# Engine issue order for the whole kernel, and the slot at which the attention probabilities are split into high and low parts

A Trainium2 kernel in Tile, reviewed for correctness before it was run.

## The reference

~~~python
import jax, jax.numpy as jnp
from jax import lax
import numpy as np
D_MODEL = 2048
BATCH = 1
SEQ = 512
DEPTH = 2
N_MIXERS = 4
HEAD_DIM = 128
N_HEADS = D_MODEL // HEAD_DIM
N_KV_HEADS = 4
GROUP = N_HEADS // N_KV_HEADS
INNER = N_HEADS * HEAD_DIM
KV_WIDTH = N_KV_HEADS * HEAD_DIM
IDX_HEADS = 16
IDX_DIM = 64
DSA_TOPK = 256
MOBA_BLOCK = 256
MOBA_TOPK = 3
RET_HEADS = 8
RET_QK_DIM = D_MODEL // RET_HEADS
RET_V_DIM = 2 * RET_QK_DIM
RET_INNER = RET_HEADS * RET_V_DIM
RET_CHUNK = 128
Q_BLOCK = 128
ROPE_THETA = 10000.0
EPS = 1e-6
NEG = -1e30
A_WIDTHS = (INNER, KV_WIDTH, KV_WIDTH, INNER, IDX_HEADS * IDX_DIM, IDX_DIM, IDX_HEADS)
B_WIDTHS = (INNER, KV_WIDTH, KV_WIDTH, INNER)
C_WIDTHS = (RET_HEADS * RET_QK_DIM, RET_HEADS * RET_QK_DIM, RET_INNER, RET_INNER)
D_WIDTHS = (INNER, INNER, INNER, INNER, N_HEADS)
kernel_name = "hybrid_dsa_moba_retnet_fox_trunk"
def n_layers_of(m):
    return len(range(m, DEPTH, N_MIXERS))
def split_cols(z, widths):
    cuts = [int(c) for c in np.cumsum(widths)[:-1]]
    return jnp.split(z, cuts, axis=-1)
def rms_norm(x, g):
    xf = x.astype(jnp.float32)
    y = xf * lax.rsqrt(jnp.mean(xf * xf, axis=-1, keepdims=True) + EPS)
    return (y * g.astype(jnp.float32)).astype(x.dtype)
def rope(x, pos):
    d = x.shape[-1]
    inv = ROPE_THETA ** (-jnp.arange(0, d, 2, dtype=jnp.float32) / d)
    ang = pos.astype(jnp.float32)[:, None] * inv[None, :]
    cos = jnp.cos(ang)[None, :, None, :]
    sin = jnp.sin(ang)[None, :, None, :]
    x1, x2 = jnp.split(x.astype(jnp.float32), 2, axis=-1)
    return jnp.concatenate([x1 * cos - x2 * sin, x1 * sin + x2 * cos], axis=-1).astype(x.dtype)
def sweep_query_blocks(fn, T):
    starts = jnp.arange(T // Q_BLOCK, dtype=jnp.int32) * Q_BLOCK
    out = lax.map(fn, starts)
    _, B, _, w = out.shape
    return jnp.swapaxes(out, 0, 1).reshape(B, T, w)
def batched_gather(src, idx):
    return jax.vmap(lambda s, i: s[i])(src, idx)
def dsa_mixer(h, w_in, q_g, k_g, w_out):
    B, T, _ = h.shape
    pos = jnp.arange(T, dtype=jnp.int32)
    q, k, v, gate, qi, ki, wi = split_cols(h @ w_in, A_WIDTHS)
    q = rope(rms_norm(q.reshape(B, T, N_HEADS, HEAD_DIM), q_g), pos)
    k = rope(rms_norm(k.reshape(B, T, N_KV_HEADS, HEAD_DIM), k_g), pos)
    v = v.reshape(B, T, N_KV_HEADS, HEAD_DIM)
    qi = rope(qi.reshape(B, T, IDX_HEADS, IDX_DIM), pos).astype(jnp.float32)
    ki = rope(ki.reshape(B, T, 1, IDX_DIM), pos)[:, :, 0].astype(jnp.float32)
    wi = wi.astype(jnp.float32) * IDX_HEADS ** -0.5
    n_keep = min(DSA_TOPK, T // 4)
    scale = HEAD_DIM ** -0.5
    def block(start):
        tq = start + jnp.arange(Q_BLOCK, dtype=jnp.int32)
        qib = lax.dynamic_slice_in_dim(qi, start, Q_BLOCK, axis=1)
        wib = lax.dynamic_slice_in_dim(wi, start, Q_BLOCK, axis=1)
        rel = jax.nn.relu(jnp.einsum('bqhd,bsd->bqhs', qib, ki) * IDX_DIM ** -0.5)
        score = jnp.einsum('bqh,bqhs->bqs', wib, rel)
        causal = pos[None, :] <= tq[:, None]
        score = jnp.where(causal[None], score, NEG)
        _, sel = lax.top_k(score, n_keep)
        valid = sel <= tq[None, :, None]
        k_sel = batched_gather(k, sel)
        v_sel = batched_gather(v, sel)
        qb = lax.dynamic_slice_in_dim(q, start, Q_BLOCK, axis=1).reshape(B, Q_BLOCK, N_KV_HEADS, GROUP, HEAD_DIM)
        logits = jnp.einsum('bqgrd,bqkgd->bqgrk', qb, k_sel).astype(jnp.float32) * scale
        logits = jnp.where(valid[:, :, None, None, :], logits, NEG)
        p = jax.nn.softmax(logits, axis=-1).astype(v.dtype)
        o = jnp.einsum('bqgrk,bqkgd->bqgrd', p, v_sel)
        return o.reshape(B, Q_BLOCK, INNER)
    o = sweep_query_blocks(block, T)
    return (jax.nn.silu(gate) * o) @ w_out
def moba_mixer(h, w_in, q_g, k_g, w_out):
    B, T, _ = h.shape
    pos = jnp.arange(T, dtype=jnp.int32)
    q, k, v, gate = split_cols(h @ w_in, B_WIDTHS)
    q = rope(rms_norm(q.reshape(B, T, N_HEADS, HEAD_DIM), q_g), pos)
    k = rope(rms_norm(k.reshape(B, T, N_KV_HEADS, HEAD_DIM), k_g), pos)
    v = v.reshape(B, T, N_KV_HEADS, HEAD_DIM)
    n_blocks = -(-T // MOBA_BLOCK)
    pad = n_blocks * MOBA_BLOCK - T
    kb = jnp.pad(k, ((0, 0), (0, pad), (0, 0), (0, 0))).reshape(B, n_blocks, MOBA_BLOCK, N_KV_HEADS, HEAD_DIM)
    vb = jnp.pad(v, ((0, 0), (0, pad), (0, 0), (0, 0))).reshape(B, n_blocks, MOBA_BLOCK, N_KV_HEADS, HEAD_DIM)
    k_mean = jnp.mean(kb.astype(jnp.float32), axis=2)
    kbt = kb.transpose(0, 3, 1, 2, 4)
    vbt = vb.transpose(0, 3, 1, 2, 4)
    n_sel = min(MOBA_TOPK, n_blocks - 1)
    gather2 = jax.vmap(jax.vmap(lambda s, i: s[i]))
    scale = HEAD_DIM ** -0.5
    def block(start):
        tq = start + jnp.arange(Q_BLOCK, dtype=jnp.int32)
        own = start // MOBA_BLOCK
        qb = lax.dynamic_slice_in_dim(q, start, Q_BLOCK, axis=1).reshape(B, Q_BLOCK, N_KV_HEADS, GROUP, HEAD_DIM)
        k_own = lax.dynamic_index_in_dim(kb, own, axis=1, keepdims=False)
        v_own = lax.dynamic_index_in_dim(vb, own, axis=1, keepdims=False)
        own_pos = own * MOBA_BLOCK + jnp.arange(MOBA_BLOCK, dtype=jnp.int32)
        l_own = jnp.einsum('bqgrd,bsgd->bqgrs', qb, k_own).astype(jnp.float32) * scale
        l_own = jnp.where((own_pos[None, :] <= tq[:, None])[None, :, None, None, :], l_own, NEG)
        if n_sel == 0:
            p = jax.nn.softmax(l_own, axis=-1).astype(v.dtype)
            o = jnp.einsum('bqgrs,bsgd->bqgrd', p, v_own)
        else:
            gscore = jnp.einsum('bqgrd,bngd->bqgn', qb.astype(jnp.float32), k_mean)
            past = jnp.arange(n_blocks, dtype=jnp.int32) < own
            gscore = jnp.where(past, gscore, NEG)
            _, sel = lax.top_k(gscore, n_sel)
            valid = sel < own
            sel_t = jnp.swapaxes(sel, 1, 2)
            k_sel = gather2(kbt, sel_t)
            v_sel = gather2(vbt, sel_t)
            l_sel = jnp.einsum('bqgrd,bgqnsd->bqgrns', qb, k_sel).astype(jnp.float32) * scale
            l_sel = jnp.where(valid[:, :, :, None, :, None], l_sel, NEG)
            n_k = n_sel * MOBA_BLOCK
            logits = jnp.concatenate([l_sel.reshape(B, Q_BLOCK, N_KV_HEADS, GROUP, n_k), l_own], axis=-1)
            p = jax.nn.softmax(logits, axis=-1).astype(v.dtype)
            p_sel = p[..., :n_k].reshape(B, Q_BLOCK, N_KV_HEADS, GROUP, n_sel, MOBA_BLOCK)
            p_own = p[..., n_k:]
            o = (jnp.einsum('bqgrns,bgqnsd->bqgrd', p_sel, v_sel)
                 + jnp.einsum('bqgrs,bsgd->bqgrd', p_own, v_own))
        return o.reshape(B, Q_BLOCK, INNER)
    o = sweep_query_blocks(block, T)
    return (jax.nn.silu(gate) * o) @ w_out
def retention_mixer(h, w_in, gn_g, w_out):
    B, T, _ = h.shape
    pos = jnp.arange(T, dtype=jnp.int32)
    q, k, v, gate = split_cols(h @ w_in, C_WIDTHS)
    q = rope(q.reshape(B, T, RET_HEADS, RET_QK_DIM), pos).astype(jnp.float32)
    k = rope(k.reshape(B, T, RET_HEADS, RET_QK_DIM), pos).astype(jnp.float32) * RET_QK_DIM ** -0.5
    v = v.reshape(B, T, RET_HEADS, RET_V_DIM).astype(jnp.float32)
    log_gamma = jnp.log(1.0 - 2.0 ** (-5.0 - jnp.arange(RET_HEADS, dtype=jnp.float32)))
    i = jnp.arange(RET_CHUNK, dtype=jnp.float32)
    diff = i[:, None] - i[None, :]
    decay_mask = jnp.where(diff >= 0, jnp.exp(jnp.maximum(diff, 0.0)[None] * log_gamma[:, None, None]), 0.0)
    q_decay = jnp.exp((i[:, None] + 1.0) * log_gamma[None, :])
    k_decay = jnp.exp((RET_CHUNK - 1.0 - i[:, None]) * log_gamma[None, :])
    chunk_decay = jnp.exp(RET_CHUNK * log_gamma)
    n_chunks = T // RET_CHUNK
    def to_chunks(a):
        return jnp.swapaxes(a.reshape(B, n_chunks, RET_CHUNK, *a.shape[2:]), 0, 1)
    def step(state, inp):
        qc, kc, vc = inp
        inner = jnp.einsum('bihd,bjhd->bhij', qc, kc) * decay_mask[None]
        o = (jnp.einsum('bhij,bjhv->bihv', inner, vc)
             + jnp.einsum('bihd,bhdv->bihv', qc * q_decay[None, :, :, None], state))
        state = (state * chunk_decay[None, :, None, None]
                 + jnp.einsum('bjhd,bjhv->bhdv', kc * k_decay[None, :, :, None], vc))
        return state, o
    s0 = jnp.zeros((B, RET_HEADS, RET_QK_DIM, RET_V_DIM), jnp.float32)
    _, o = lax.scan(step, s0, (to_chunks(q), to_chunks(k), to_chunks(v)))
    o = jnp.swapaxes(o, 0, 1).reshape(B, T, RET_HEADS, RET_V_DIM)
    mu = jnp.mean(o, axis=-1, keepdims=True)
    var = jnp.mean(jnp.square(o - mu), axis=-1, keepdims=True)
    o = ((o - mu) * lax.rsqrt(var + EPS)).reshape(B, T, RET_INNER) * gn_g.astype(jnp.float32)
    return (jax.nn.silu(gate) * o.astype(h.dtype)) @ w_out
def fox_mixer(h, w_in, f_bias, q_g, k_g, w_out):
    B, T, _ = h.shape
    pos = jnp.arange(T, dtype=jnp.int32)
    q, k, v, gate, f_logit = split_cols(h @ w_in, D_WIDTHS)
    q = rms_norm(q.reshape(B, T, N_HEADS, HEAD_DIM), q_g)
    k = rms_norm(k.reshape(B, T, N_HEADS, HEAD_DIM), k_g)
    v = v.reshape(B, T, N_HEADS, HEAD_DIM)
    log_f = jax.nn.log_sigmoid((f_logit + f_bias).astype(jnp.float32))
    cum_t = jnp.swapaxes(lax.cumsum(log_f, axis=1), 1, 2)
    scale = HEAD_DIM ** -0.5
    def block(start):
        tq = start + jnp.arange(Q_BLOCK, dtype=jnp.int32)
        qb = lax.dynamic_slice_in_dim(q, start, Q_BLOCK, axis=1)
        cq = lax.dynamic_slice_in_dim(cum_t, start, Q_BLOCK, axis=2)
        logits = (jnp.einsum('bqhd,bshd->bhqs', qb, k).astype(jnp.float32) * scale
                  + cq[..., None] - cum_t[:, :, None, :])
        logits = jnp.where((pos[None, :] <= tq[:, None])[None, None], logits, NEG)
        p = jax.nn.softmax(logits, axis=-1).astype(v.dtype)
        o = jnp.einsum('bhqs,bshd->bqhd', p, v)
        return o.reshape(B, Q_BLOCK, INNER)
    o = sweep_query_blocks(block, T)
    return (jax.nn.silu(gate) * o) @ w_out
def setup_inputs(seed: int = 0) -> dict:
    key = jax.random.key(seed)
    ks = jax.random.split(key, 21)
    nA, nB, nC, nD = (n_layers_of(m) for m in range(N_MIXERS))
    def dense(k, shape, fan_in):
        return jax.random.normal(k, shape, jnp.float32) * fan_in ** -0.5
    def gain(k, shape):
        return 1.0 + 0.02 * jax.random.normal(k, shape, jnp.float32)
    return {
        'x': jax.random.normal(ks[0], (BATCH, SEQ, D_MODEL), jnp.float32),
        'a_norm': gain(ks[1], (nA, D_MODEL)),
        'a_w_in': dense(ks[2], (nA, D_MODEL, sum(A_WIDTHS)), D_MODEL),
        'a_q_norm': gain(ks[3], (nA, HEAD_DIM)),
        'a_k_norm': gain(ks[4], (nA, HEAD_DIM)),
        'a_w_out': dense(ks[5], (nA, INNER, D_MODEL), INNER),
        'b_norm': gain(ks[6], (nB, D_MODEL)),
        'b_w_in': dense(ks[7], (nB, D_MODEL, sum(B_WIDTHS)), D_MODEL),
        'b_q_norm': gain(ks[8], (nB, HEAD_DIM)),
        'b_k_norm': gain(ks[9], (nB, HEAD_DIM)),
        'b_w_out': dense(ks[10], (nB, INNER, D_MODEL), INNER),
        'c_norm': gain(ks[11], (nC, D_MODEL)),
        'c_w_in': dense(ks[12], (nC, D_MODEL, sum(C_WIDTHS)), D_MODEL),
        'c_gn': gain(ks[13], (nC, RET_INNER)),
        'c_w_out': dense(ks[14], (nC, RET_INNER, D_MODEL), RET_INNER),
        'd_norm': gain(ks[15], (nD, D_MODEL)),
        'd_w_in': dense(ks[16], (nD, D_MODEL, sum(D_WIDTHS)), D_MODEL),
        'd_f_bias': jax.random.uniform(ks[17], (nD, N_HEADS), jnp.float32, minval=1.0, maxval=4.0),
        'd_q_norm': gain(ks[18], (nD, HEAD_DIM)),
        'd_k_norm': gain(ks[19], (nD, HEAD_DIM)),
        'd_w_out': dense(ks[20], (nD, INNER, D_MODEL), INNER),
    }
def reference(x, a_norm, a_w_in, a_q_norm, a_k_norm, a_w_out,
              b_norm, b_w_in, b_q_norm, b_k_norm, b_w_out,
              c_norm, c_w_in, c_gn, c_w_out,
              d_norm, d_w_in, d_f_bias, d_q_norm, d_k_norm, d_w_out):
    h = x
    for i in range(DEPTH):
        m = i % N_MIXERS
        j = i // N_MIXERS
        if m == 0:
            h = h + dsa_mixer(rms_norm(h, a_norm[j]), a_w_in[j], a_q_norm[j], a_k_norm[j], a_w_out[j])
        elif m == 1:
            h = h + moba_mixer(rms_norm(h, b_norm[j]), b_w_in[j], b_q_norm[j], b_k_norm[j], b_w_out[j])
        elif m == 2:
            h = h + retention_mixer(rms_norm(h, c_norm[j]), c_w_in[j], c_gn[j], c_w_out[j])
        else:
            h = h + fox_mixer(rms_norm(h, d_norm[j]), d_w_in[j], d_f_bias[j], d_q_norm[j], d_k_norm[j], d_w_out[j])
    return h
_drawn_inputs = setup_inputs
def setup_inputs(seed=0):
    import zlib
    import numpy as np
    out = dict(_drawn_inputs(seed))
    spreads = {}
    factors = {'a_norm': 4.894,
     'a_q_norm': 8.0,
     'a_k_norm': 8.0,
     'b_norm': 8.0,
     'b_q_norm': 8.0,
     'b_k_norm': 8.0}
    for name, (base, spread) in spreads.items():
        noise = np.random.default_rng([zlib.crc32(name.encode()), seed]).standard_normal(out[name].shape)
        drawn = base * np.exp(spread * noise) if base else spread * noise
        out[name] = __import__('jax').numpy.asarray(drawn.astype(out[name].dtype))
    for name, factor in factors.items():
        out[name] = (out[name] * factor).astype(out[name].dtype)
    return out
~~~

## The kernel before

This version passed the check below.

~~~python
from contextlib import ExitStack
from types import SimpleNamespace
import numpy as np
import concourse.bass as bass
import concourse.tile as tile
from concourse import mybir
from concourse.masks import make_identity
F32 = mybir.dt.float32
F32R = mybir.dt.float32r
BF = mybir.dt.bfloat16
AF = mybir.ActivationFunctionType
OP = mybir.AluOpType
PSUM = bass.MemoryType.PSUM
DRAM = bass.MemoryType.DRAM
P = 128
T = 512
D = 2048
KT = D // P
NQ = T // P
HEADS = 16
GROUP = 4
IDXH = 16
KEEP = 128
EPS = 1e-6
NEG = -1e30
GONE = -3e38
BASE = {1: 0, 0: 2, 2: 3, 3: 6}
QOFF = {qt: b * P for qt, b in BASE.items()}
BANK = {3: (0, 0), 2: (1, 0), 0: (1, 384), 1: (2, 0)}
BLK = 32
class Tile:
    def __init__(self, name, src, X, done, cols=P, t0=0, single=False):
        self.name, self.src, self.X, self.done, self.cols, self.t0 = name, src, X, done, cols, t0
        self.single = single
        self.raw = [None] * 4
        self.cut = [None] * 4
        self.z = None
class Paced:
    def __init__(self, engine, per_column):
        self.engine, self.per_column, self.until = engine, per_column, 0.0
    def __getattr__(self, name):
        f = getattr(self.engine, name)
        def issue(out, *args, **kw):
            n = int(np.prod(out.shape[1:])) if name != "max" else int(np.prod(args[0].shape[1:]))
            self.until += 0.07 + self.per_column * n
            return f(out, *args, **kw)
        return issue
    def slot(self, t):
        self.until = max(self.until, t)
class Layer:
    def __init__(self, L, w, wo, X, qg, kg):
        self.L, self.w, self.wo, self.X, self.qg, self.kg = L, w, wo, X, qg, kg
        self.q, self.sc, self.g, self.B, self.V, self.K = {}, {}, {}, {}, {}, {}
        self.qslot = {}
        self.head = 0
        self.slot = -10
        self.open = True
def build(tc, a):
    nc = tc.nc
    ctx = ExitStack()
    pool = lambda name, bufs=1, **k: ctx.enter_context(tc.tile_pool(name=name, bufs=bufs, **k))
    cp = pool("const")
    ap = pool("acts")
    bp = pool("branch")
    wp = pool("weights")
    kp = pool("work")
    dp = pool("dram", space=DRAM)
    pp = pool("psum", space=PSUM)
    E = mybir.EngineType
    ctx.enter_context(tc.manual_schedule(engines={E.PE, E.SP}))
    opening = ExitStack()
    opening.enter_context(tc.manual_schedule(engines={E.Activation, E.DVE, E.Pool}))
    def t512(tag, name, dt=F32, bufs=None, p=None, cols=T):
        return (p or kp).tile([P, cols], dt, tag=tag, name=name, **({"bufs": bufs} if bufs else {}))
    def tmp(name):
        return t512("t", name, bufs=5)
    def small(tag, name, bufs=2):
        return kp.tile([P, NQ], F32, tag=tag, name=name, bufs=bufs)
    def ps(tag, name, bufs):
        return pp.tile([P, T], F32, tag=tag, name=name, bufs=bufs)
    pss = lambda name: ps("s", name, 3)
    psm = lambda name: ps("sm", name, 1)
    units = []
    hooks = {}
    fill = []
    now = [0]
    SPLIT = 2
    def later(k, f, first=False):
        fs = hooks.setdefault(now[0] + k, [])
        fs.insert(0 if first else len(fs), f)
    def at(slot, f):
        hooks.setdefault(slot, []).append(f)
    OPENING = 46
    SLOT, SPARE = 2.6, 0.5
    dve, gps = Paced(nc.vector, 1.05e-3), Paced(nc.gpsimd, 2.1e-3)
    loads = []
    def plan_loads():
        seen = {}
        for i, (t, q) in enumerate(units):
            key = (t.name, q if t.single else q // 2)
            if key not in seen:
                seen[key] = len(loads)
                loads.append([t, q, 1 if t.single else 2, i])
            loads[seen[key]][3] = i
    RAW = 3
    issued = [0]
    def load(upto, most=99):
        while most and issued[0] < len(loads) and (issued[0] < RAW or loads[issued[0] - RAW][3] <= upto):
            t, q, m, _ = loads[issued[0]]
            raw = wp.tile([P, 4 * m, t.cols], F32, tag="raw", name=f"raw_{t.name}_{q}", bufs=RAW)
            src = t.src.rearrange("p (k n) -> p k n", n=t.cols)
            nc.sync.dma_start(raw, src[:, 4 * q:4 * (q + m)])
            for k in range(m):
                t.raw[q + k] = raw[:, 4 * k:4 * k + 4]
            issued[0] += 1
            most -= 1
    def split(i):
        if i >= len(units):
            return
        t, q = units[i]
        hi = wp.tile([P, 4, t.cols], F32R, tag="whi", name=f"whi_{t.name}_{q}", bufs=3)
        lo = wp.tile([P, 4, t.cols], F32R, tag="wlo", name=f"wlo_{t.name}_{q}", bufs=3)
        r = t.raw[q]
        nc.scalar.copy(hi, r)
        eng = gps if fill else dve
        eng.tensor_tensor(lo, r, hi.bitcast(F32), op=OP.subtract)
        t.cut[q] = (hi, lo)
    def products(i):
        t, q = units[i]
        if q == 0:
            t.z = ps("pj", f"z_{t.name}", 3)
        hi, lo = t.cut[q]
        o = t.z[:t.cols, :T - t.t0]
        for k in range(4):
            kt = 4 * q + k
            xh, xl = (x[:, t.t0:] for x in t.X[kt])
            nc.tensor.matmul(o, lhsT=hi[:, k], rhs=xh, start=kt == 0, stop=False)
            nc.tensor.matmul(o, lhsT=hi[:, k], rhs=xl, start=False, stop=False)
            nc.tensor.matmul(o, lhsT=lo[:, k], rhs=xh, start=False, stop=kt == KT - 1)
        if q == 3:
            t.done(t.z)
    def add(t, quarters=range(4)):
        units.extend((t, q) for q in quarters)
    gains = cp.tile([P, 2 * KT + 4], F32, name="gains")
    ident = cp.tile([P, P], F32, name="ident")
    make_identity(nc, ident)
    ones = cp.tile([P, 1], F32, name="ones")
    dve.memset(ones, 1.0)
    ones_bf = cp.tile([P, 1], BF, name="ones_bf")
    dve.memset(ones_bf, 1.0)
    mhalf = cp.tile([P, NQ], F32, name="mhalf")
    dve.memset(mhalf, -0.5)
    cos = cp.tile([P, T], F32, name="cos")
    sin = cp.tile([P, T], F32, name="sin")
    mask = cp.tile([P, 1280], BF, name="mask")
    def colsum(sq, name):
        t = psm(name)
        for j in range(NQ):
            nc.tensor.matmul(t[:, j:j + 1], lhsT=sq[:, j * P:(j + 1) * P], rhs=ones, start=True, stop=True)
        return t[:, :NQ]
    def bcast(col, name):
        t = psm(name)
        for j in range(NQ):
            nc.tensor.transpose(t[:, j * P:(j + 1) * P], col[:, j:j + 1].to_broadcast([P, P]), ident)
        return t
    def cut_hi(hi, src):
        nc.scalar.copy(hi, src)
    def cut_lo(lo, src, hi):
        dve.tensor_tensor(lo, src, hi.bitcast(F32), op=OP.subtract)
    def layer_stats(Y, ssum):
        L = Y.L
        s = colsum(ssum, f"ss{L}")
        def columns():
            ms = small("ms", f"ms{L}", 1)
            dve.tensor_scalar(ms, s, 1.0 / D, EPS, op0=OP.mult, op1=OP.add)
            Y.rc = small("rc", f"rc{L}", 1)
            gps.tensor_tensor(Y.rc, ms, mhalf, op=OP.pow)
            Y.ce = small("ce", f"ce{L}", 1)
            dve.tensor_scalar(Y.ce, ms, EPS, None, op0=OP.mult)
            Y.cq = small("cq", f"cq{L}", 1)
            dve.tensor_scalar(Y.cq, ms, EPS * P, None, op0=OP.mult)
        def rows():
            b = bcast(Y.rc, f"rb{L}")
            def keep():
                Y.rstd = cp.tile([P, T], F32, tag="rstd", name=f"rstd{L}")
                nc.scalar.copy(Y.rstd, b)
            later(1, keep)
        later(1, columns)
        later(2, rows)
    def rope(z, g, name):
        t1 = tmp(f"t1_{name}")
        t2 = tmp(f"t2_{name}")
        dve.scalar_tensor_tensor(t1, z, g, cos, op0=OP.mult, op1=OP.mult)
        for o, i in ((0, 64), (64, 0)):
            dve.scalar_tensor_tensor(t2[o:o + 64], z[i:i + 64], g[i:i + 64], sin[i:i + 64],
                                           op0=OP.mult, op1=OP.mult)
        dve.tensor_tensor(t1, t1, t2, op=OP.add)
        return t1
    def square(z, name):
        sq = t512("sq", f"sq_{name}", bufs=1)
        nc.scalar.activation(sq, z, AF.Square)
        return sq
    class Norm:
        def __init__(self, z, name):
            self.name = name
            self.sq = square(z, name)
            self.b = [t512(f"b{i}", f"b{i}_{name}", BF, bufs=1) for i in range(3)]
            nc.scalar.copy(self.b[0], self.sq)
        def middle(self):
            dve.tensor_tensor(self.sq, self.sq, self.b[0], op=OP.subtract)
            nc.scalar.copy(self.b[1], self.sq)
            dve.tensor_tensor(self.b[2], self.sq, self.b[1], op=OP.subtract)
        def sums(self):
            t = psm(f"cs_{self.name}")
            for j in range(NQ):
                for i in range(3):
                    nc.tensor.matmul(t[:, j:j + 1], lhsT=self.b[i][:, j * P:(j + 1) * P], rhs=ones_bf,
                                     start=i == 0, stop=i == 2)
            return t[:, :NQ]
    def k_tile(Y, g):
        n = f"k{Y.L}_{g}"
        early = Y.L == 0 and g == 1
        v = SimpleNamespace()
        def s1():
            v.n = Norm(v.z, n)
            v.r = rope(v.z, Y.kg, n)
        def s2():
            v.n.middle()
        def s2b():
            v.s = v.n.sums()
        def s3():
            u = small("u", f"u_{n}")
            dve.scalar_tensor_tensor(u, v.s, 1.0 / P, Y.ce, op0=OP.mult, op1=OP.add)
            v.rk = small("rk", f"rk_{n}", 1)
            gps.tensor_tensor(v.rk, u, mhalf, op=OP.pow)
        def s4():
            v.b = bcast(v.rk, f"b_{n}")
        def s5():
            dve.tensor_tensor(v.r, v.r, v.b, op=OP.mult)
            p, th, tl = (bp, "bh15", "bl15") if early else (kp, "kh", "kl")
            kh = t512(th, f"kh_{n}", F32R, p=p)
            kl = t512(tl, f"kl_{n}", F32R, p=p)
            cut_hi(kh, v.r)
            Y.K[g] = (kh, kl)
        def s6():
            cut_lo(Y.K[g][1], v.r, Y.K[g][0])
        def done(z):
            v.z = z
            for k, f in ((1, s1), (2, s2), (3, s2b), (4, s3), (5, s4), (6, s5), (7, s6)):
                later(k, f)
        add(Tile(n, Y.w[16 + g], Y.X, done))
    def v_tile(Y, g):
        n = f"v{Y.L}_{g}"
        early = Y.L == 0 and g == 1
        v = SimpleNamespace()
        def s1():
            v.t = tmp(f"vt_{n}")
            dve.tensor_tensor(v.t, v.z, Y.rstd, op=OP.mult)
        def s2():
            v.p = psm(f"tv_{n}")
            for j in range(NQ):
                nc.tensor.transpose(v.p[:, j * P:(j + 1) * P], v.t[:, j * P:(j + 1) * P], ident)
        def s3():
            p, th, tl = (bp, "bh14", "bl14") if early else (kp, "vh", "vl")
            vh = t512(th, f"vh_{n}", F32R, p=p)
            vl = t512(tl, f"vl_{n}", F32R, p=p)
            cut_hi(vh, v.p)
            cut_lo(vl, v.p, vh)
            Y.V[g] = (vh, vl)
        def done(z):
            v.z = z
            for k, f in ((1, s1), (2, s2), (3, s3)):
                later(k, f)
        add(Tile(n, Y.w[20 + g], Y.X, done))
    def q_tile(Y, h):
        n = f"q{Y.L}_{h}"
        early = Y.L == 0 and h < 8
        v = SimpleNamespace()
        def s1():
            v.n = Norm(v.z, n)
            v.r = rope(v.z, Y.qg, n)
        def s2b():
            v.s = v.n.sums()
        def s2():
            v.n.middle()
            p, th, tl = (bp, f"bh{9 - h % 4}", f"bl{9 - h % 4}") if early else (kp, "qh", "ql")
            qh = t512(th, f"qh_{n}", F32R, p=p)
            ql = t512(tl, f"ql_{n}", F32R, p=p)
            cut_hi(qh, v.r)
            cut_lo(ql, v.r, qh)
            Y.q[h] = (qh, ql)
        def s3():
            u = small("u", f"u_{n}")
            dve.tensor_tensor(u, v.s, Y.cq, op=OP.add)
            sc = small("sc", f"sc_{n}", 6)
            gps.tensor_tensor(sc, u, mhalf, op=OP.pow)
            Y.sc[h] = sc
        def done(z):
            v.z = z
            Y.qslot[h] = now[0]
            for k, f in ((1, s1), (2, s2), (3 + early, s2b), (4 + early, s3)):
                later(k, f)
        add(Tile(n, Y.w[h], Y.X, done))
    def g_tile(Y, h):
        n = f"g{Y.L}_{h}"
        early = Y.L == 0 and h < 8
        v = SimpleNamespace()
        def s1():
            v.gz = tmp(f"gz_{n}")
            dve.tensor_tensor(v.gz, v.z, Y.rstd, op=OP.mult)
            v.th = tmp(f"th_{n}")
            nc.scalar.activation(v.th, v.gz, AF.Tanh, scale=0.5)
        def s2():
            if early:
                u = t512(f"b{'hl'[h % 2]}{11 - h % 4 // 2}", f"gu_{n}", p=bp)
            else:
                u = t512("gu", f"gu_{n}", bufs=2)
            dve.scalar_tensor_tensor(u, v.th, 1.0, v.gz, op0=OP.add, op1=OP.mult)
            Y.g[h] = u
        def done(z):
            v.z = z
            later(1, s1)
            later(2, s2)
        add(Tile(n, Y.w[24 + h], Y.X, done))
    QT = (3, 2, 0, 1)
    def attend(Y, h):
        n = f"{Y.L}_{h}"
        qh, ql = Y.q.pop(h)
        kh, kl = Y.K[h // GROUP]
        v = SimpleNamespace()
        banks = [pss(f"s{i}_{n}") for i in range(3)]
        part = {qt: banks[b][:, c:c + (qt + 1) * P] for qt, (b, c) in BANK.items()}
        for qt in QT:
            w = (qt + 1) * P
            tok = slice(qt * P, qt * P + P)
            nc.tensor.matmul(part[qt], lhsT=qh[:, tok], rhs=kh[:, :w], start=True, stop=False)
            nc.tensor.matmul(part[qt], lhsT=qh[:, tok], rhs=kl[:, :w], start=False, stop=False)
            nc.tensor.matmul(part[qt], lhsT=ql[:, tok], rhs=kh[:, :w], start=False, stop=True)
        def soft():
            v.S = t512("S", f"S{n}", cols=1280)
            v.sm = small("sm", f"sm{n}", 1)
            sc = Y.sc.pop(h)
            mx = small("mx", f"mx{n}", 1)
            nb = small("nb", f"nb{n}", 1)
            for qt in QT:
                off, w, c = QOFF[qt], (qt + 1) * P, slice(qt, qt + 1)
                s = v.S[:, off:off + w]
                dve.tensor_tensor_reduce(s, part[qt], mask[:, off:off + w], op0=OP.add, op1=OP.max,
                                               scale=1.0, scalar=GONE, accum_out=mx[:, c])
                dve.scalar_tensor_tensor(nb[:, c], mx[:, c], -1.0, sc[:, c], op0=OP.mult, op1=OP.mult)
                nc.scalar.activation(s, s, AF.Exp, bias=nb[:, c], scale=sc[:, c], accum_out=v.sm[:, c])
        def norm():
            ri = small("ri", f"ri{n}", 1)
            dve.reciprocal(ri, v.sm)
            for qt in QT:
                r = v.S[:, QOFF[qt]:QOFF[qt] + (qt + 1) * P]
                nc.scalar.activation(r, r, AF.Copy, scale=ri[:, qt:qt + 1])
        def turn():
            u = t512("ph", f"u{n}", cols=1280)
            for j in range(4):
                src = v.S.rearrange("p (t j a) -> p j t a", j=4, a=BLK)[:, j]
                dve.transpose(u.rearrange("p (j t b) -> p j t b", j=4, b=BLK)[:, j], src)
            v.u = u
            v.t = t512("S", f"pt{n}", cols=1280)
        def move(js):
            for j in js:
                for i in range(4):
                    nc.sync.dma_start(v.t[BLK * j:BLK * j + BLK, 320 * i:320 * i + 320],
                                      v.u[BLK * i:BLK * i + BLK, 320 * j:320 * j + 320])
        def cuts(hi, lo):
            if 0 in hi:
                v.ph = t512("ph", f"ph{n}", F32R, cols=1280)
                v.pl = t512("pl", f"pl{n}", F32R, cols=1280)
            for i in hi:
                o = slice(640 * i, 640 * i + 640)
                cut_hi(v.ph[:, o], v.t[:, o])
            for i in lo:
                o = slice(640 * i, 640 * i + 640)
                cut_lo(v.pl[:, o], v.t[:, o], v.ph[:, o])
        def pv():
            vh, vl = Y.V[h // GROUP]
            v.o = ps("o", f"o{n}", 1)
            o = v.o.rearrange("p (q i b) -> p q i b", q=NQ, b=BLK)
            hi, lo = (x.rearrange("p (i t b) -> p t i b", i=4, b=BLK) for x in (v.ph, v.pl))
            runs = ((0, slice(0, 3, 2), slice(BASE[0], BASE[2] + 1, 1)),
                    (0, slice(1, 4, 2), slice(BASE[1], BASE[3] + 1, 6)),
                    (1, slice(1, 4), slice(BASE[1] + 1, BASE[3] + 2, 3)),
                    (2, slice(2, 4), slice(BASE[2] + 2, BASE[3] + 3, 3)),
                    (3, slice(3, 4), slice(BASE[3] + 3, BASE[3] + 4)))
            for c, (l, r) in enumerate(((vh, hi), (vl, hi), (vh, lo))):
                for m, (kt, q, t) in enumerate(runs):
                    nc.tensor.matmul(o[:, q], lhsT=l[:, kt * P:kt * P + P], rhs=r[:, t],
                                     start=m == 0 and c == 0, stop=m == 4 and c == 2)
        def gate():
            v.og = tmp(f"og{n}")
            dve.scalar_tensor_tensor(v.og, v.o, 0.5, Y.g.pop(h), op0=OP.mult, op1=OP.mult)
            bh = t512(f"bh{h}", f"bh{n}", F32R, p=bp)
            cut_hi(bh, v.og)
            bl = t512(f"bl{h}", f"bl{n}", F32R, p=bp)
            Y.B[h] = (bh, bl)
        def rest():
            cut_lo(Y.B[h][1], v.og, Y.B[h][0])
        later(1, soft, True)
        for k, f in ((2, norm), (2, turn), (3, lambda: move((0, 1))), (4, lambda: move((2, 3))),
                     (7, lambda: cuts((0, 1), (0, 1))), (9, pv), (10, gate), (11, rest)):
            later(k, f)
    def maybe_attend(Y):
        h = Y.head
        apart = 7 if h >= HEADS - 2 or (Y.L == 0 and h < 12) else 8
        if h < HEADS and Y.open and h in Y.qslot and now[0] >= Y.qslot[h] + 4 and now[0] >= Y.slot + apart:
            Y.head, Y.slot = h + 1, now[0]
            attend(Y, h)
    def mixer_tiles(Y):
        for g in range(HEADS // GROUP):
            k_tile(Y, g)
            v_tile(Y, g)
            for h in range(GROUP * g, GROUP * g + GROUP):
                q_tile(Y, h)
                if h % GROUP:
                    g_tile(Y, h - 1)
            g_tile(Y, h)
    def out_tiles(Y, evac):
        ts = []
        for n in range(KT):
            ts.append(Tile(f"o{Y.L}_{n}", Y.wo[n], Y.B, lambda z, n=n: evac(n, z), single=n < 3))
        for t in ts[:3]:
            add(t, range(3))
        for t in ts[:3]:
            add(t, (3,))
        for t in ts[3:]:
            add(t)
    X0, X1 = {}, {}
    A = Layer(0, a["w_a"], a["w_ao"], X0, gains[:, 32:33], gains[:, 33:34])
    B = Layer(1, a["w_b"], a["w_bo"], X1, gains[:, 34:35], gains[:, 35:36])
    A.open = False
    xs = [t512(f"b{'hl'[kt % 2]}{kt // 2}", f"x{kt}", p=bp) for kt in range(KT)]
    def take(X, kt, x, g, L):
        xh = t512(f"xh{kt}", f"xh{L}_{kt}", F32R, p=ap)
        xl = t512(f"xl{kt}", f"xl{L}_{kt}", F32R, p=ap)
        nc.scalar.activation(xh, x, AF.Copy, scale=g)
        dve.scalar_tensor_tensor(xl, x, g, xh.bitcast(F32), op0=OP.mult, op1=OP.subtract)
        X[kt] = (xh, xl)
    ssum = t512("S", "ssum0", cols=1280)[:, :T]
    def x_square(kt):
        if kt == 0:
            nc.scalar.activation(ssum, xs[kt], AF.Square)
        else:
            sq = square(xs[kt], f"x{kt}")
            gps.tensor_tensor(ssum, ssum, sq, op=OP.add)
    cosi = t512("bh15", "cosi", p=bp)
    sini = t512("bl15", "sini", p=bp)
    KH = t512("bh14", "KH", F32R, p=bp)
    KL = t512("bl14", "KL", F32R, p=bp)
    wi = t512("bh13", "wi", p=bp)
    wc = t512("bl8", "wc", p=bp)[:, :NQ * IDXH].rearrange("p (j h) -> p j h", h=IDXH)
    acc = {qt: t512(tag, f"acc{qt}", p=bp) for qt, tag in ((1, "bl13"), (2, "bh12"), (3, "bl12"))}
    NI = T - P
    def key_tile():
        v = SimpleNamespace()
        def s1():
            v.k2 = tmp("ki2")
            for o, i in ((0, 32), (32, 0)):
                nc.scalar.copy(v.k2[o:o + 32], v.z[i:i + 32])
            nc.scalar.copy(wi[:16], v.z[64:80])
            v.kr = tmp("kir")
            dve.tensor_tensor(v.kr[:64], v.z[:64], cosi[:64], op=OP.mult)
            dve.tensor_tensor(v.k2[:64], v.k2[:64], sini[:64], op=OP.mult)
            dve.tensor_tensor(v.kr[:64], v.kr[:64], v.k2[:64], op=OP.add)
        def s2():
            for o in (0, 64):
                nc.scalar.copy(KH[o:o + 64], v.kr[:64])
            v.t = psm("wt")
            for j in range(1, NQ):
                nc.tensor.transpose(v.t[:, 16 * j:16 * j + 16], wi[:16, j * P:(j + 1) * P], ident[:16, :16])
        def s3():
            for o in (0, 64):
                dve.tensor_tensor(KL[o:o + 64], v.kr[:64], KH[:64].bitcast(F32), op=OP.subtract)
            dve.tensor_copy(wc[:, 1:], v.t[:, 16:64].rearrange("p (j h) -> p j h", h=16))
        def done(z):
            v.z = z
            for k, f in ((1, s1), (2, s2), (3, s3)):
                later(k, f)
        return Tile("idx", a["w_idx"], X0, done, cols=80, single=True)
    def index_tile(j):
        v = SimpleNamespace()
        def s1():
            v.sw = tmp(f"sw{j}")
            for o, i in ((0, 32), (32, 0), (64, 96), (96, 64)):
                nc.scalar.copy(v.sw[o:o + 32, :NI], v.z[i:i + 32, :NI])
            v.r = tmp(f"qir{j}")
            dve.tensor_tensor(v.r[:, :NI], v.z[:, :NI], cosi[:, P:], op=OP.mult)
        def s2():
            dve.tensor_tensor(v.sw[:, :NI], v.sw[:, :NI], sini[:, P:], op=OP.mult)
            gps.tensor_tensor(v.r[:, :NI], v.r[:, :NI], v.sw[:, :NI], op=OP.add)
        def s3():
            v.Q = []
            for b in range(2):
                s = slice(64 * b, 64 * b + 64)
                Q = t512(f"b{'hl'[b]}{11 - j % 2}", f"Q{2 * j + b}", F32R, p=bp)
                nc.scalar.copy(Q[s, :NI], v.r[s, :NI])
                v.Q.append(Q)
        def s4():
            for b in range(2):
                s = slice(64 * b, 64 * b + 64)
                o = slice(64 - 64 * b, 128 - 64 * b)
                dve.tensor_tensor(v.Q[b][o, :NI], v.r[s, :NI], v.Q[b][s, :NI].bitcast(F32),
                                        op=OP.subtract)
        def score(b):
            v.b = {}
            for qt in (3, 2, 1):
                w = (qt + 1) * P
                S = v.b[qt] = pss(f"is{2 * j + b}_{qt}")
                lt = v.Q[b][:, (qt - 1) * P:qt * P]
                nc.tensor.matmul(S[:, :w], lhsT=lt, rhs=KH[:, :w], start=True, stop=False)
                nc.tensor.matmul(S[:, :w], lhsT=lt, rhs=KL[:, :w], start=False, stop=True)
        def gather(b):
            h = 2 * j + b
            for qt in (3, 2, 1):
                w = (qt + 1) * P
                rel = tmp(f"rel{h}_{qt}")
                c = wc[:, qt, h:h + 1]
                nc.scalar.activation(rel[:, :w], v.b[qt][:, :w], AF.Relu)
                if h == 0:
                    dve.tensor_scalar(acc[qt][:, :w], rel[:, :w], c, None, op0=OP.mult)
                else:
                    dve.scalar_tensor_tensor(acc[qt][:, :w], rel[:, :w], c, acc[qt][:, :w],
                                                   op0=OP.mult, op1=OP.add)
        def done(z):
            v.z = z
            for k, f in ((1, s1), (2, s2), (3, s3), (4, s4), (6, lambda: score(0)),
                         (7, lambda: (gather(0), score(1))), (8, lambda: gather(1))):
                later(k, f)
            if j == IDXH // 2 - 1:
                later(8, scale)
        return Tile(f"qi{j}", a["w_a"][40 + j], X0, done, t0=P, single=j == 0)
    m8 = {}
    def scale():
        for qt in (1, 2, 3):
            m8[qt] = t512(f"b{'hlh'[qt - 1]}{5 - qt // 3}", f"m8_{qt}", p=bp)[:, :8]
        c = small("u", "rc2")
        dve.tensor_scalar(c, A.rc, 1.0 / 32, None, op0=OP.mult)
        for qt in (3, 2, 1):
            w = (qt + 1) * P
            s = acc[qt][:, :w]
            dve.scalar_tensor_tensor(c[:, qt:qt + 1], A.rc[:, qt:qt + 1], 1.0, c[:, qt:qt + 1],
                                           op0=OP.mult, op1=OP.mult)
            dve.scalar_tensor_tensor(s, s, c[:, qt:qt + 1], A.rstd[:, :w], op0=OP.mult, op1=OP.mult)
            d = acc[qt][:, qt * P:w]
            gps.affine_select(d, d, pattern=[[-1, P]], base=0, channel_multiplier=1,
                                    compare_op=OP.is_ge, fill=NEG)
        for r in range(KEEP // 8):
            for qt in (3, 2, 1):
                fill.append(lambda qt=qt: best(qt))
            for qt in (3, 2, 1):
                fill.append(lambda qt=qt: strike(qt))
        for qt in (3, 2, 1):
            fill.append(lambda qt=qt: to_mask(qt))
    def best(qt):
        dve.max(m8[qt], acc[qt][:, :(qt + 1) * P])
    def strike(qt):
        s = acc[qt][:, :(qt + 1) * P]
        dve.match_replace(s, m8[qt], s, GONE)
    def to_mask(qt):
        w = (qt + 1) * P
        dve.tensor_scalar(mask[:, QOFF[qt]:QOFF[qt] + w], acc[qt][:, :w], GONE / 2, NEG,
                                op0=OP.is_gt, op1=OP.mult)
        if qt == 1:
            A.open = True
    def causal(qt):
        w = (qt + 1) * P
        m = mask[:, QOFF[qt]:QOFF[qt] + w]
        nc.gpsimd.memset(m, 0.0)
        gps.affine_select(m, m, pattern=[[-1, w]], base=qt * P, channel_multiplier=1,
                                compare_op=OP.is_ge, fill=NEG)
    h1 = dp.tile([KT, P, T], F32, name="h1")
    ssum1 = []
    def residual(src, n, L):
        res = tmp(f"res{L}_{n}")
        nc.sync.dma_start(res, src[n])
        return res
    res = {}
    def evac0(n, z):
        def s1():
            r = res.pop((0, n))
            dve.tensor_tensor(r, z, r, op=OP.add)
            nc.sync.dma_start(h1[n], r)
            take(X1, n, r, gains[:, KT + n:KT + n + 1], 1)
            if n == 0:
                ssum1.append(t512("S", "ssum1", cols=1280)[:, :T])
                nc.scalar.activation(ssum1[0], r, AF.Square)
            else:
                sq = square(r, f"h{n}")
                gps.tensor_tensor(ssum1[0], ssum1[0], sq, op=OP.add)
        later(1, s1)
        if n == KT - 1:
            later(4, lambda: layer_stats(B, ssum1[0]))
    def evac1(n, z):
        def s1():
            r = res.pop((1, n))
            w = T // 2 if n == KT - 1 else T
            for c in range(0, T, w):
                dve.tensor_tensor(r[:, c:c + w], z[:, c:c + w], r[:, c:c + w], op=OP.add)
                nc.sync.dma_start(a["out"][n][:, c:c + w], r[:, c:c + w])
        later(1, s1)
    first = (key_tile(), index_tile(0))
    for q in range(4):
        for t in first:
            add(t, (q,))
    for j in range(1, IDXH // 2):
        add(index_tile(j))
    mixer_tiles(A)
    first_out = len(units)
    out_tiles(A, evac0)
    second = len(units)
    mixer_tiles(B)
    second_out = len(units)
    out_tiles(B, evac1)
    for L, start, src in ((0, first_out, a["xT"]), (1, second_out, h1)):
        for i in range(start, start + 4 * KT):
            t, q = units[i]
            if q == 2:
                n = int(t.name.split("_")[1])
                at(i, lambda n=n, L=L, src=src: res.__setitem__((L, n), residual(src, n, L)))
    for qt in (1, 2, 3):
        at(first_out + 20 + qt, lambda qt=qt: causal(qt))
    for kt in range(KT):
        at(9 + 7 * kt // 4, lambda kt=kt: x_square(kt))
    at(38, lambda: layer_stats(A, ssum))
    plan_loads()
    def load_x(q):
        for kt in range(4 * q, 4 * q + 4):
            nc.sync.dma_start(xs[kt], a["xT"][kt])
    def take_x(q):
        for kt in range(4 * q, 4 * q + 4):
            take(X0, kt, xs[kt], gains[:, kt:kt + 1], 0)
    idle = t512("bh9", "idle", BF, p=bp)
    dve.memset(idle, 0.0)
    cold = ps("o", "cold", 1)
    for _ in range(9):
        nc.tensor.matmul(cold, lhsT=idle[:, :P], rhs=idle, start=True, stop=True)
    load(-1, 1)
    nc.sync.dma_start(gains, a["gains"])
    load_x(0)
    load(-1, 2)
    load_x(1)
    causal(0)
    split(0)
    take_x(0)
    split(1)
    for i in range(len(units)):
        now[0] = i
        if i == OPENING:
            opening.close()
        dve.slot(i * SLOT)
        gps.slot(i * SLOT)
        if i in (2, 4):
            take_x(i // 2 + 1)
        split(i + SPLIT)
        if i == 0:
            take_x(1)
        if i in (0, 1):
            load(i + SPLIT, 1)
            load_x(i + 2)
        load(i + SPLIT)
        if i == 1:
            for n, t in (("cosi", cosi), ("sini", sini), ("cos", cos), ("sin", sin)):
                nc.sync.dma_start(t, a[n])
        products(i)
        maybe_attend(A if i < second else B)
        pending = hooks.get(i, [])
        while pending:
            pending.pop(0)()
        while fill and dve.until < (i + 1) * SLOT - SPARE:
            fill.pop(0)()
    for i in sorted(k for k in hooks if k >= len(units)):
        now[0] = i
        maybe_attend(B)
        for f in hooks[i]:
            f()
    ctx.close()
def _rope_tables(d, copies):
    inv = 10000.0 ** (-np.arange(0, d, 2, dtype=np.float32) / np.float32(d))
    ang = np.arange(T, dtype=np.float32)[None, :] * inv.astype(np.float32)[:, None]
    c, s = np.cos(ang).astype(np.float32), np.sin(ang).astype(np.float32)
    cos = np.concatenate([c, c] * copies)
    by_source = np.concatenate([s, -s] * copies)
    by_target = np.concatenate([-s, s] * copies)
    return cos, by_source, by_target
def _tiles(w, width=P):
    k, n = w.shape
    return np.ascontiguousarray(
        w.reshape(k // P, P, n // width, width).transpose(2, 1, 0, 3)).reshape(n // width, P, (k // P) * width)
def kernel(**inputs):
    import concourse.bacc as bacc
    from concourse.bass_utils import run_bass_kernel_spmd
    i = {k: np.asarray(v) for k, v in inputs.items()}
    wa = i["a_w_in"][0]
    cos, sin, _ = _rope_tables(128, 1)
    cosi, _, sini = _rope_tables(64, 2)
    gains = np.concatenate([i["a_norm"][0].reshape(KT, P).T, i["b_norm"][0].reshape(KT, P).T,
                            i["a_q_norm"][0][:, None], i["a_k_norm"][0][:, None],
                            i["b_q_norm"][0][:, None], i["b_k_norm"][0][:, None]], axis=1)
    arrays = {
        "xT": np.ascontiguousarray(i["x"][0].T).reshape(KT, P, T),
        "gains": np.ascontiguousarray(gains),
        "w_a": _tiles(wa[:, :6144]),
        "w_idx": _tiles(wa[:, 6144:], 80)[0],
        "w_ao": _tiles(i["a_w_out"][0]),
        "w_b": _tiles(i["b_w_in"][0]),
        "w_bo": _tiles(i["b_w_out"][0]),
        "cos": cos, "sin": sin, "cosi": cosi, "sini": sini,
    }
    nc = bacc.Bacc("TRN2", target_bir_lowering=False, num_devices=1)
    a = {k: nc.dram_tensor(k, v.shape, mybir.dt.from_np(v.dtype), kind="ExternalInput").ap()
         for k, v in arrays.items()}
    a["out"] = nc.dram_tensor("out", (KT, P, T), F32, kind="ExternalOutput").ap()
    with tile.TileContext(nc) as tc:
        build(tc, a)
    r = run_bass_kernel_spmd(nc, [arrays], core_ids=[0])
    out = np.asarray(r.results[0]["out"])
    return np.ascontiguousarray(out.reshape(D, T).T).reshape(1, T, D)
~~~

## The change

All five engines now follow the written program order for the whole kernel, where before ScalarE, VectorE and GpSimd were held to it only for the first 46 slots. The hand-built slot timetable thus fixes the order on every queue. The high/low cut of the transposed probabilities moves from slot 7 to slot 8 after a head's scores. This gives the block-moving DMAs of slots 3 and 4 one more slot to land before in-order ScalarE and VectorE reach their readers.

~~~diff
--- before.py
+++ after.py
@@ -66,11 +66,9 @@
     kp = pool("work")
     dp = pool("dram", space=DRAM)
     pp = pool("psum", space=PSUM)
     E = mybir.EngineType
-    ctx.enter_context(tc.manual_schedule(engines={E.PE, E.SP}))
-    opening = ExitStack()
-    opening.enter_context(tc.manual_schedule(engines={E.Activation, E.DVE, E.Pool}))
+    ctx.enter_context(tc.manual_schedule(engines={E.PE, E.SP, E.Activation, E.DVE, E.Pool}))
     def t512(tag, name, dt=F32, bufs=None, p=None, cols=T):
         return (p or kp).tile([P, cols], dt, tag=tag, name=name, **({"bufs": bufs} if bufs else {}))
     def tmp(name):
         return t512("t", name, bufs=5)
@@ -89,9 +87,8 @@
         fs = hooks.setdefault(now[0] + k, [])
         fs.insert(0 if first else len(fs), f)
     def at(slot, f):
         hooks.setdefault(slot, []).append(f)
-    OPENING = 46
     SLOT, SPARE = 2.6, 0.5
     dve, gps = Paced(nc.vector, 1.05e-3), Paced(nc.gpsimd, 2.1e-3)
     loads = []
     def plan_loads():
@@ -401,9 +398,9 @@
         def rest():
             cut_lo(Y.B[h][1], v.og, Y.B[h][0])
         later(1, soft, True)
         for k, f in ((2, norm), (2, turn), (3, lambda: move((0, 1))), (4, lambda: move((2, 3))),
-                     (7, lambda: cuts((0, 1), (0, 1))), (9, pv), (10, gate), (11, rest)):
+                     (8, lambda: cuts((0, 1), (0, 1))), (9, pv), (10, gate), (11, rest)):
             later(k, f)
     def maybe_attend(Y):
         h = Y.head
         apart = 7 if h >= HEADS - 2 or (Y.L == 0 and h < 12) else 8
@@ -648,10 +645,8 @@
     take_x(0)
     split(1)
     for i in range(len(units)):
         now[0] = i
-        if i == OPENING:
-            opening.close()
         dve.slot(i * SLOT)
         gps.slot(i * SLOT)
         if i in (2, 4):
             take_x(i // 2 + 1)
~~~

## The check

The check is the build for the chip, then a run in the instruction-level simulator with its race detector on. The run must end, and the outputs must be finite and agree with the reference within bounds. The ways it can end:

A. it passes
B. a data race: two accesses to the same memory (SBUF, PSUM or DRAM) that nothing orders, a PSUM bank conflict among them
C. a semaphore race: a wait that different increments can meet, or an increment or clear that is not ordered with a wait and can change what the wait sees
D. deadlock or hang: instructions wait on each other for ever, whether the build finds the cycle, the simulator stops, or the run times out
E. NaN or inf turns up in an output or on the way
F. wrong values: finite, but they differ from the reference by more than the check allows
G. a read of memory that was never written or still holds another tile's data, or an access out of bounds
H. the build refuses the kernel: no space, an operand or instruction that the hardware rules do not allow, or a check of the builder such as low-precision accumulation
I. the chip stops the program with an error

## The review, before the run

The arithmetic is unchanged, so shapes, dtypes, masks and accumulation flags keep the standing of the version that passed. What changes is issue order. With every engine in program order, a tile's first write must not precede, on the same queue, the last access of the tile whose slot it needs. Each single-buffered tag near the moved step has to be checked for this.

**Tag "S" (least trusted).** `t512("S", ...)` passes no `bufs`, and `kp = pool("work")` has `bufs=1`, so there is one slot. Each head uses it twice:
- `S{n}` is first written in `soft` at s+1 and last read in `turn` at s+2.
- `pt{n}` is written by the DMAs of `move` at s+3 and s+4. It is read by `cut_hi` on ScalarE and `cut_lo` on VectorE inside `cuts`, now at s+8.

The next head's `soft` writes `S{n+1}` into the same slot with `dve.tensor_tensor_reduce`. The spacing is `apart = 7 if h >= HEADS - 2 or (Y.L == 0 and h < 12) else 8`.

With spacing 7, the next attend is at s+7 and its `soft` is at s+8, the same slot as the old head's `cuts`. Registration is `later(1, soft, True)`, which does `fs.insert(0, f)`. `cuts` was appended back at slot s, so `soft` of head h+1 runs first.

The VectorE queue therefore reads: `tensor_tensor_reduce` into `S{n+1}`, then later `cut_lo` from `pt{n}`. The first needs `pt{n}` released, and the release needs the second. On ScalarE, the `Exp` activations on `S{n+1}` likewise precede `cut_hi`. The cycle has no exit.

Before the change, `cuts` ran at s+7, ahead of `soft` at s+8. VectorE and ScalarE could also be reordered after slot 46.

**Is spacing 7 reached?** The index tiles take units 0 to 35, so `scale` fills the list at slot 43. Sixteen rounds of `best` and `strike` on widths 256, 384 and 512 cost about 45 us of paced VectorE time. At 2.6 us a slot, `A.open` comes no earlier than about slot 60. Heads 0 and 1 finish projection at slots 47 and 51, so both are ready. Head 1 then attends exactly 7 slots after head 0, and the first pair already meets the cycle. The pairs ending in heads 14 and 15 also use 7.

With spacing 8, `soft` is at s+9, after `cuts`, and is safe.

**Tag "ph".** `u{n}` is read by `move` at s+3 and s+4, and `ph{n}` is written at s+8 and read by `pv` at s+9. The next `turn` is at s+9 or later. At s+9 `pv` was appended first, so the order is safe.

**Tag "pl" and PSUM "o".** Each is reused 7 slots later, after `pv` and `gate` respectively. Safe.

**PSUM "s".** There are three buffers. `soft` reads them at s+1 and the next attend writes at s+7. Safe.

**DMA to cuts.** Tile tracks the eight-plus-eight `dma_start` writes into `v.t`. A later reader only gains margin.

**Early q tiles.** `bh9`..`bh6` are shared by heads h and h+4. With ScalarE in order, `cut_hi` of q4 at about slot 89 needs head 0 attended by then. That depends on when the mask opens and is a second possible order cycle.

**Semaphores and races.** Tile generates all waits, and none is written by hand. Bank sharing is unchanged.

**Numerics, NaN, unwritten reads.** No operand changes. `Y.sc`, `Y.q` and `Y.B` are filled at the same slots as before.

The cycle is over a pool slot, so it should be found while the kernel is built.

Chances: A 4%, B 1%, C 0.5%, D 92%, E 0.5%, F 0.5%, G 0.5%, H 1%, I 0%.

Forecast: D

## The result

The version deadlocked.

~~~text
DeadlockException: Deadlock detected!
Tile S0_1_2626 (needed by I-2630, InstCustomDveAnt from kernel.py::46) is waiting for a slot of tag 'S' of pool 'work' (bufs=1); all of that tag's slots are held by pt0_0_2463.
Tile raw_g0_4_0_2708 (needed by I-2709, InstDMACopy from kernel.py::109) is waiting for a slot of tag 'raw' of pool 'weights' (bufs=3); all of that tag's slots are held by raw_q0_4_2_2492, raw_q0_5_0_2547, raw_q0_5_2_2612.
If the tiles on a line above must be live at the same time, raise bufs= for their tag or give some of them another tag.
  line 712, in kernel: with tile.TileContext(nc) as tc:
~~~

## The repair

A later version passed the same check. Against the failing version:

~~~diff
--- before.py
+++ after.py
@@ -397,7 +397,7 @@
             Y.B[h] = (bh, bl)
         def rest():
             cut_lo(Y.B[h][1], v.og, Y.B[h][0])
-        later(1, soft, True)
+        later(1, soft)
         for k, f in ((2, norm), (2, turn), (3, lambda: move((0, 1))), (4, lambda: move((2, 3))),
                      (8, lambda: cuts((0, 1), (0, 1))), (9, pv), (10, gate), (11, rest)):
             later(k, f)
~~~

## Why

**The lines.** These lines meet on one slot of memory.

- `v.S = t512("S", f"S{n}", cols=1280)` and `v.t = t512("S", f"pt{n}", cols=1280)` share tag "S". No `bufs` is passed, so the tag has the one slot of `pool("work")`.
- The change moves `cuts`, the last reader of `pt`, to `(8, lambda: cuts((0, 1), (0, 1)))`.
- `later(1, soft, True)` puts `soft` at the front of its hook list through `fs.insert(0 if first else len(fs), f)`.

The other half of the change, `manual_schedule` over all five engines for the whole kernel, makes that written order binding on ScalarE and VectorE.

**The count.** The numbers in the tool's names fit one counter shared by tiles and instructions. With it, the slot can be read off.

- Head 0's projection ends at slot 47 and head 1's at slot 51. Both then wait for `A.open`.
- `raw_q0_5_2_2612` is loaded in slot 83, when `raw_q0_4_0` has its last unit 85 within `i + SPLIT`. Its DMA takes 2613.
- The twelve matmuls of `products(83)` take 2614 to 2625. `S0_1_2626` is therefore the first thing created by the hooks of slot 83.
- `sm`, `mx` and `nb` take 2627 to 2629. I-2630 is then the first `tensor_tensor_reduce`, and line 46 is the `return f(out, *args, **kw)` of `Paced`.

So head 1 attended at slot 82. With `apart` equal to 7, head 0 attended at slot 75. Head 0's `turn` ran at 77 and its `cuts` fell at 75 + 8 = 83, the same slot as head 1's `soft`. As a check, from `pt0_0_2463` in slot 77 the known work counts 4 + 12 + 8 + 4 ids to `raw_q0_4_2_2492` in slot 79, which fits exactly.

**The cycle.** In code order `pt0_0` is the holder and comes first. It is written by `move` at slots 78 and 79. I-2630, the waiter, comes next, at the front of slot 83. Head 0's `cuts` comes after it in the same slot.

I-2630 waits for `pt0_0` to be released. That release needs `cut_lo`, queued behind I-2630 on VectorE, and `cut_hi`, queued on ScalarE behind the `Exp` activations that need I-2630's result.

**The second line of the message is a consequence.** The three `raw` holders are loaded before slot 85, and the waiter `raw_g0_4_0` is loaded in slot 85. Their release needs the copy and subtract in `split` for units 86 and later, issued from slot 84 on. These sit behind the stuck queues.

**The repair.** The one changed line, `later(1, soft)`, appends. Head 0's `cuts` was put in the list of slot 83 back at slot 75, so head 1's `soft`, added at slot 82, now follows it. The reads of `pt0_0` stand ahead of head 1's `soft` on both queues and the slot comes free. This cures the order; it does not silence the check. The tool's hint to raise `bufs=` was not taken. The repair leaves the `raw` tag alone.

**Not settled.** Each half of the change alone (all engines in order with `cuts` at 7, or `cuts` at 8 with the old scheduling) was not run. By reading, the first puts `cuts` one slot ahead of `soft`. The second leaves ScalarE and VectorE free to take `cuts` first. Whether later pairs at spacing 7 would have locked too is not shown, since the build stops at the first.

## On a chip

Nothing was run, because the build found the cycle and stopped. If the same order were emitted with its waits, it would hang: the Trainium skill, on its page "TensorE: Matmul & The Clock Gate", states that the ScalarE and VectorE queues are strictly first-in first-out, so the readers of `pt0_0` could not overtake the stuck instructions ahead of them. This rests on that page and the code; no chip run is shown.

## The review in hindsight

The forecast and the cause were both right. The deciding step followed `later(1, soft, True)` into `fs.insert(0, f)`, set it beside the spacing of 7, and concluded "`soft` of head h+1 runs first" in the slot that now also holds `cuts`. It also named heads 0 and 1 as the first pair, and the message names `S0_1` and `pt0_0`.

One loose end is real. Under "Early q tiles" the review left "a second possible order cycle" open, because it had only bounded the opening of the mask by "no earlier than about slot 60". The tool's numbers place head 0's attend at slot 75, well before the write of q4 at about slot 89. The tool reported no such wait and the repaired version passed. The review also did not foresee the `raw` wait in the message, which follows from the first cycle and changes nothing in the verdict.

## What to carry to other kernels

When a change puts more engines under strict program order, list for every single-buffered tag the last reader of the old tile and the first writer of the next. Check that the reader stands, on its own queue, ahead of that writer and of anything that waits for that writer, down to the order inside one slot's hook list. A stage moved by one slot can land in the slot of the next trip's first stage, so work it out with the smallest spacing the code allows, and look for insertions at the front of a list. When a deadlock message names several tags, find which wait comes first in code order: here the weight buffers were stuck only because of the attention buffer.
